# A change to a kernel

A Trainium2 kernel in Tile. Each change is traced through the code before it is run; then its result is given, and at the end why.

## The inputs

From the reference program:

~~~python
D_MODEL = 1024
BATCH = 1
SEQ = 256
DEPTH = 2
CHUNK = 64
N_MIXERS = 2
D_FF = 2816
S5_WIDTH = D_MODEL
S5_GROUP_CH = 16
S5_GROUPS = S5_WIDTH // S5_GROUP_CH
S5_STATE = 64
DT_MIN = 0.001
DT_MAX = 0.1
GMLP_BLOCK = 128
GMLP_WIDTH = D_MODEL
GMLP_HEADS = 8
GMLP_HEAD_CH = GMLP_WIDTH // GMLP_HEADS
DN_ALPHA = (2.0 * DEPTH) ** 0.25
DN_BETA = (8.0 * DEPTH) ** -0.25
LN_EPS = 1e-5
N_S5_LAYERS = (DEPTH + 1) // 2
N_GMLP_LAYERS = DEPTH // 2
kernel_name = "hybrid_s5_gmlp_macaron_deepnorm"
~~~

The reference program's inputs, by name, type and shape:

~~~text
x: float32 [1, 256, 1024]
ln_g: float32 [2, 3, 1024]
ln_b: float32 [2, 3, 1024]
ffn_w_in: float32 [2, 2, 1024, 5632]
ffn_w_out: float32 [2, 2, 2816, 1024]
s5_w_in: float32 [1, 1024, 1024]
s5_a_re: float32 [1, 64, 64]
s5_a_im: float32 [1, 64, 64]
s5_log_dt: float32 [1, 64]
s5_b_re: float32 [1, 64, 64, 16]
s5_b_im: float32 [1, 64, 64, 16]
s5_c_re: float32 [1, 64, 16, 64]
s5_c_im: float32 [1, 64, 16, 64]
s5_d: float32 [1, 1024]
s5_w_glu: float32 [1, 1024, 1024]
s5_b_glu: float32 [1, 1024]
s5_w_out: float32 [1, 1024, 1024]
g_w_in: float32 [1, 1024, 2048]
g_b_in: float32 [1, 2048]
g_ln_g: float32 [1, 1024]
g_ln_b: float32 [1, 1024]
g_w_s: float32 [1, 8, 128, 128]
g_b_s: float32 [1, 8, 128]
g_w_out: float32 [1, 1024, 1024]
~~~

## The kernel

This version passes the check below. Parts that the changes do not touch are left out, as marked.

~~~python
import math
from contextlib import ExitStack
import concourse.bass as bass
import concourse.tile as tile
from concourse import mybir
from concourse.masks import make_identity
from concourse._compat import with_exitstack
F32 = mybir.dt.float32
F32R = mybir.dt.float32r
I32 = mybir.dt.int32
AF = mybir.ActivationFunctionType
ALU = mybir.AluOpType
PSUM = bass.MemoryType.PSUM
P = 128
D = 1024
KD = D // P
SEQ = 256
DFF = 2816
FC = 256
NCH = DFF // FC
ALPHA = math.sqrt(2.0)
EPS = 1e-5
HEADS = 8
PAIRS = 32
CT = 8
T = 4
NS = SEQ // T
TWO_PI = (6.28125, 0.0019350051879882812, 3.019916050561733e-07)
LN2 = (0.693359375, -2.12194440e-4)
ROUND = 1.5 * 2.0 ** 23
SUB = 2048
SUBS = (("ffn", 0, 0), ("s5", 0, 1), ("ffn", 0, 2), ("ffn", 1, 0), ("gmlp", 1, 1), ("ffn", 1, 2))
N_SPLIT = 5
N_RAW = 3
N_Q = 6
PREP_US = 1.4
class Stream:
    def __init__(self, nc, raw_pool, split_pool):
        self.nc, self.raw_pool, self.split_pool = nc, raw_pool, split_pool
        self.specs, self.raws, self.parts = [], {}, {}
        self.n_loaded = self.n_split = self.n_done = 0
        self.background = []
        self.limit = None
        self.early = lambda: None
        self.lazy = False
        self.unfinished = []
    def add(self, *parts):
        self.specs.append(parts)
        return len(self.specs) - 1
    def load(self):
        i = self.n_loaded
        raw = self.raw_pool.tile([P, SUB], F32, tag="raw", name=f"raw{i}")
        for dst, src in self.specs[i]:
            self.nc.sync.dma_start(out=dst(raw), in_=src)
        self.raws[i] = raw
        self.n_loaded += 1
    def next_block(self):
        i = self.n_split
        if i == self.n_loaded:
            self.load()
        raw = self.raws.pop(i)
        hi = self.split_pool.tile([P, SUB], F32R, tag="hi", name=f"hi{i}")
        lo = self.split_pool.tile([P, SUB], F32R, tag="lo", name=f"lo{i}")
        self.parts[i] = (hi, lo)
        self.n_split += 1
        return raw, hi, lo
    def finish(self):
        todo, self.unfinished = self.unfinished, []
        for f in todo:
            f()
    def split(self, pieces=1, eng=None):
        nc = self.nc
        if self.lazy:
# ... lines 74 to 84 left out
    def split_pieces(self, n):
        nc = self.nc
        raw, hi, lo = self.next_block()
        def piece(p):
            s = slice(p * SUB // n, (p + 1) * SUB // n)
            nc.scalar.copy(hi[:, s], raw[:, s])
            nc.vector.tensor_tensor(lo[:, s], raw[:, s], hi[:, s].bitcast(F32), op=ALU.subtract)
        return piece
    def split_slowly(self):
        nc = self.nc
        raw, hi, lo = self.next_block()
        nc.scalar.copy(hi, raw)
        def rest(p):
            s = slice(p, p + SUB // 2)
            nc.vector.tensor_tensor(lo[:, s], raw[:, s], hi[:, s].bitcast(F32), op=ALU.subtract)
            if p and self.n_loaded < len(self.specs):
                self.load()
        return [lambda p=p: rest(p) for p in (0, SUB // 2)]
    def fill(self):
        end = len(self.specs) if self.limit is None else self.limit
        while self.n_loaded < end and self.n_loaded - self.n_split + len(self.unfinished) < N_RAW:
            self.load()
    def tick(self, n=1, pieces=1, eng=None):
        self.finish()
        self.fill()
        while n and self.n_split < len(self.specs) and self.n_split - self.n_done < N_SPLIT:
            self.split(pieces, eng)
            self.fill()
            n -= 1
        if self.background:
            self.background.pop(0)()
    def get(self, i):
        while self.n_split <= i:
            assert self.n_split - self.n_done < N_SPLIT
            self.tick()
        if self.n_split - i <= len(self.unfinished):
            self.finish()
        return self.parts[i]
    def done(self, i):
        self.parts.pop(i)
        self.n_done += 1
@with_exitstack
def hybrid(ctx: ExitStack, tc: tile.TileContext, a: dict, out: bass.AP, subs=SUBS):
    nc = tc.nc
    pool = lambda name, bufs, **kw: ctx.enter_context(tc.tile_pool(name=name, bufs=bufs, **kw))
# ... lines 130 to 133 left out
    g_p = pool("g", 2)
# ... lines 135 to 139 left out
    ident = const.tile([P, P], F32, name="ident")
    make_identity(nc, ident)
    zero = const.tile([P, P], F32R, name="zero")
    nc.gpsimd.memset(zero.bitcast(F32), 0.0)
    mhalf = const.tile([P, 1], F32, name="mhalf")
    nc.gpsimd.memset(mhalf, -0.5)
    h = [const.tile([P, D], F32, name=f"h{t}") for t in range(2)]
    xt = xt_p.tile([P, 2, 2, KD, P], F32R, name="xt")
    xth, xtl = ([xt[:, t, j] for t in range(2)] for j in range(2))
    ws = Stream(nc, raw_p, split_p)
    def transpose_split(src, hi, lo, n, perm=False):
        ps = mm_p.tile([P, 512], F32, tag="mm", name="tps")
        for j in range(n):
            nc.tensor.transpose(ps[:, j * P:(j + 1) * P], src[:, j * P:(j + 1) * P], ident)
        v = ps[:, :n * P].rearrange("p (n t) -> p n t", n=n)
        if perm:
            v = v.rearrange("p n (k t) -> p n t k", t=T)
            hi, lo = (x.rearrange("p n (t k) -> p n t k", t=T) for x in (hi, lo))
        nc.scalar.copy(hi, v)
        nc.vector.tensor_tensor(lo, v, hi.bitcast(F32), op=ALU.subtract)
    def make_xt(t, perm=False, parts=range(2)):
        for g in parts:
            s = slice(4 * g, 4 * g + 4)
            transpose_split(h[t][:, 512 * g:512 * g + 512], xth[t][:, s], xtl[t][:, s], 4, perm)
    def mm3(ps, xh, xl, wh, wl, start, stop):
        nc.tensor.matmul(ps, xh, wh, start=start, stop=False)
        nc.tensor.matmul(ps, xh, wl, start=False, stop=False)
        nc.tensor.matmul(ps, xl, wh, start=False, stop=stop)
    def mm3t(ps, wh, wl, k, start, stop):
        xh, xl = (xt[:, :, j, k] for j in range(2))
        nc.tensor.matmul(ps, wh, xh, start=start, stop=False)
        nc.tensor.matmul(ps, wh, xl, start=False, stop=False)
        nc.tensor.matmul(ps, wl, xh, start=False, stop=stop)
    def load_ln(li, si, eng):
        g = ln_p.tile([P, D], F32, tag="gam", name="gam")
        b = ln_p.tile([P, D], F32, tag="bet", name="bet")
        eng.dma_start(out=g, in_=a["ln_g"][li, si:si + 1, :].broadcast_to([P, D]))
        eng.dma_start(out=b, in_=a["ln_b"][li, si:si + 1, :].broadcast_to([P, D]))
        return g, b
    def rstd_of(mv, eps):
        rstd = st_p.tile([P, 2], F32, tag="rstd", name="rstd")
        nc.gpsimd.tensor_scalar(rstd[:, 0:1], mv[:, 1:2], eps, 1.0, op0=ALU.add, op1=ALU.mult)
        nc.gpsimd.tensor_tensor(rstd[:, 1:2], rstd[:, 0:1], mhalf, op=ALU.pow)
        return rstd[:, 1:2]
    def normalize(dst, src, mv, rstd, g, b):
        for n in range(2):
            s = slice(512 * n, 512 * n + 512)
            nc.vector.scalar_tensor_tensor(src[:, s], in0=src[:, s], scalar=mv[:, 0:1], in1=g[:, s], op0=ALU.subtract, op1=ALU.mult)
        for n in range(2):
            s = slice(512 * n, 512 * n + 512)
            nc.vector.scalar_tensor_tensor(dst[:, s], in0=src[:, s], scalar=rstd, in1=b[:, s], op0=ALU.mult, op1=ALU.add)
    def layernorm_half(t, acc, n, hscale, sums=None):
        if sums is None:
            sums = (ln_p.tile([P, D], F32, tag="r", name="r", bufs=2), st_p.tile([P, 2, 6], F32, tag="bst", name="bst"))
        r, st = sums
        s = slice(512 * n, 512 * n + 512)
        nc.vector.scalar_tensor_tensor(r[:, s], in0=h[t][:, s], scalar=hscale, in1=acc, op0=ALU.mult, op1=ALU.add)
        nc.vector.bn_stats(st[:, n], r[:, s])
        return sums
    def layernorm(t, acc, gb, hscale, eps, sums):
        r, st = layernorm_half(t, acc[1], 1, hscale, sums)
        mv = st_p.tile([P, 2], F32, tag="mv", name="mv")
        nc.vector.bn_aggr(mv, st)
        normalize(h[t], r, mv, rstd_of(mv, eps), *gb)
    def add_cols(w, col, width):
        ids = []
        for kh in range(2):
            src = w[512 * kh:512 * kh + 512, col:col + width].rearrange("(k p) n -> p k n", p=P)
            ids.append(ws.add((lambda raw: raw.rearrange("p (k n) -> p k n", k=4), src)))
        return ids
    def add_rows(w, row):
        src = w[row:row + 256, :].rearrange("(k p) n -> p k n", p=P)
        return ws.add((lambda raw: raw.rearrange("p (k n) -> p k n", k=2), src))
    def in_mm(ids, t, ps, ks):
        for k in ks:
            wh, wl = ws.get(ids[k // 4])
            s = slice(512 * (k % 4), 512 * (k % 4) + 512)
            mm3(ps, xth[t][:, k], xtl[t][:, k], wh[:, s], wl[:, s], k == 0, k == KD - 1)
    def done(ids):
        for i in ids:
            ws.done(i)
    def new_acc():
        return [acc_p.tile([P, 512], F32, tag="acc", name="acc") for _ in range(2)]
# ... lines 223 to 273 left out
    def ffn(ids, li, si, first, last):
# ... lines 275 to 277 left out
        def new_gt(c, m):
            if (c, m) not in gts:
                gts[c, m] = gt_p.tile([P, 2, SEQ], F32R, tag="gt", name="gt")
            return gts[c, m]
        def finish_g():
            while pend:
                c, t, g = pend.pop(0)
                ps = mm_p.tile([P, 2, P], F32, tag="mm", name="tps")
                for m in range(2):
                    nc.tensor.transpose(ps[:, m], g[:, m * P:(m + 1) * P], ident)
                for m in range(2):
                    hi, lo = (new_gt(c, m)[:, j, P * t:P * t + P] for j in range(2))
                    nc.scalar.copy(hi, ps[:, m])
                    nc.vector.tensor_tensor(lo, ps[:, m], hi.bitcast(F32), op=ALU.subtract)
        def in_act(c, t, ps):
            sgg = g_p.tile([P, 2, FC], F32, tag="sgg", name="sgg")
            sg, g = sgg[:, 0], sgg[:, 1]
            nc.scalar.activation(sg, ps[:, :FC], AF.Silu)
            nc.vector.tensor_tensor(g, ps[:, FC:], sg, op=ALU.mult)
            pend.append((c, t, g))
        def step_in(c, t):
            ps = mm_p.tile([P, 512], F32, tag="mm", name="ips")
            in_mm(ids["in"][c], t, ps, range(4))
            if t:
                finish_g()
            ws.tick()
            in_mm(ids["in"][c], t, ps, range(4, KD))
            in_act(c, t, ps)
            if t == 1:
                done(ids["in"][c])
            ws.tick()
        def chunk_in(c):
            for m in range(2):
                ps = mm_p.tile([P, 2, SEQ], F32, tag="mm", name="ips")
# ... lines 312 to 326 left out
        def act_t(c, m, ps):
            sgg = g_p.tile([P, 2, SEQ], F32, tag="sgg", name="sgg")
            sg, g = sgg[:, 0], sgg[:, 1]
            x = new_gt(c, m)
            nc.scalar.activation(sg, ps[:, 0], AF.Silu)
            nc.vector.tensor_tensor(g, ps[:, 1], sg, op=ALU.mult)
            later.append((x, g))
        later = []
        def split_gt():
            while later:
                x, g = later.pop()
                nc.scalar.copy(x[:, 0], g)
                nc.vector.tensor_tensor(x[:, 1], g, x[:, 0].bitcast(F32), op=ALU.subtract)
        def start_in():
            ps = [mm_p.tile([P, 512], F32, tag="mm", name="ips") for _ in range(2)]
# ... lines 342 to 369 left out
        def mm_out(c, t, n, kt, ps):
            gh, gl = (gts[c, kt][:, j, P * t:P * t + P] for j in range(2))
            wh, wl = ws.get(ids["out"][c])
            s = slice(D * kt + 512 * n, D * kt + 512 * n + 512)
            mm3(ps, gh, gl, wh[:, s], wl[:, s], c == 0 and kt == 0, c == NCH - 1 and kt == 1)
        def step_out(c, t):
            if c == 0:
                acc[t] = new_acc()
            for kt in range(2):
                for n in range(2):
                    mm_out(c, t, n, kt, acc[t][n])
            if t == 1:
                ws.done(ids["out"][c])
            split_gt()
            ws.tick()
# ... lines 385 to 394 left out
        ws.lazy = True
# ... lines 396 to 402 left out
        ws.lazy = False
# ... lines 404 to 409 left out
        def mm(j, t, n, kt, ps):
            wh, wl = ws.get(ids[j])
            k = 2 * j + kt
            s = slice(D * kt + 512 * n, D * kt + 512 * n + 512)
            mm3(ps, *operand(k, t), wh[:, s], wl[:, s], k == 0, k == KD - 1)
# ... lines 415 to 421 left out
    def plan_gmlp():
        cols = [add_cols(a["g_w_in"][0], c, 512) for c in (1024, 1536, 0, 512)]
        return cols, [add_rows(a["g_w_out"][0], 256 * b) for b in range(4)]
    def load_gmlp(pool):
        row = lambda ap: ap.broadcast_to([P, ap.shape[-1]])
        b_v = pool.tile([P, D], F32, name="b_v")
        nc.gpsimd.dma_start(out=b_v, in_=row(a["g_b_in"][0:1, D:2 * D]))
        vg = pool.tile([P, D], F32, name="vg")
        nc.gpsimd.dma_start(out=vg, in_=row(a["g_ln_g"][0:1, :]))
        vb = pool.tile([P, D], F32, name="vb")
        nc.gpsimd.dma_start(out=vb, in_=row(a["g_ln_b"][0:1, :]))
        b_u = load_column(pool, a["g_b_in"][0, 0:D], "b_u")
        b_s = pool.tile([P, HEADS, P], F32, name="b_s")
        nc.gpsimd.dma_start(out=b_s.rearrange("p h i -> p (h i)"), in_=row(a["g_b_s"].rearrange("o h i -> o (h i)")))
        w_s = pool.tile([P, HEADS, P], F32, name="w_s")
        nc.gpsimd.dma_start(out=w_s, in_=a["g_w_s"][0].rearrange("h i j -> i h j"))
        w_st = pool.tile([P, HEADS, P], F32, name="w_st")
        return b_v, vg, vb, b_u, b_s, w_s, w_st
    def prepare_gmlp(par):
        w_s, w_st = par[5:]
        for q in range(2):
            ps = mm_p.tile([P, 512], F32, tag="mm", name="wps")
            for j in range(4):
                nc.tensor.transpose(ps[:, j * P:(j + 1) * P], w_s[:, 4 * q + j], ident)
            nc.scalar.copy(w_st[:, 4 * q:4 * q + 4], ps.rearrange("p (h i) -> p h i", h=4))
        nc.gpsimd.memset(w_st[64:128, :, 0:64], 0.0)
    def gmlp(plan, par, pool, li, si, first, last):
        cols, rows = plan
        b_v, vg, vb, b_u, b_s, _, w_st = par
        v = [pool.tile([P, D], F32, name=f"v{t}") for t in range(2)]
        u = [pool.tile([P, SEQ], F32, name=f"u{h}") for h in range(HEADS)]
        def step_v(c, t):
            ps = mm_p.tile([P, 512], F32, tag="mm", name="zps")
            in_mm(cols[c], t, ps, range(4))
            ws.tick()
            in_mm(cols[c], t, ps, range(4, KD))
            if t == 1:
                done(cols[c])
            ws.tick()
            return c, t, ps
        def act_v(c, t, ps):
            z = v[t][:, 512 * c:512 * c + 512]
            nc.vector.tensor_tensor(z, ps, b_v[:, 512 * c:512 * c + 512], op=ALU.add)
            nc.scalar.activation(z, z, AF.Gelu_apprx_tanh)
        def step_u(hd):
            ids = cols[2 + hd // 4]
            ps = mm_p.tile([P, SEQ], F32, tag="mm", name="zps")
            for k in range(KD):
                wh, wl = ws.get(ids[k // 4])
                s = slice(512 * (k % 4) + P * (hd % 4), 512 * (k % 4) + P * (hd % 4) + P)
                mm3t(ps, wh[:, s], wl[:, s], k, k == 0, k == KD - 1)
            nc.scalar.activation(u[hd], ps, AF.Gelu_apprx_tanh, bias=b_u[:, hd:hd + 1])
            if hd % 4 == 3:
                done(ids)
            ws.tick()
        def norm_v(t):
            st = st_p.tile([P, 2, 6], F32, tag="bst", name="bst")
            for n in range(2):
                nc.vector.bn_stats(st[:, n], v[t][:, 512 * n:512 * n + 512])
            mv = st_p.tile([P, 2], F32, tag="mv", name="mv")
            nc.vector.bn_aggr(mv, st)
            normalize(v[t], v[t], mv, rstd_of(mv, EPS), vg, vb)
        def spatial(hd):
            ps = mm_p.tile([P, 2, 2, P], F32, tag="mm", name="sps")
            for j in range(2):
                for t in range(2):
                    nc.tensor.matmul(ps[:, j, t], v[t][:, (hd + j) * P:(hd + j + 1) * P], w_st[:, hd + j], start=True, stop=True)
            for j in range(2):
                us = u[hd + j].rearrange("p (t i) -> p t i", t=2)
                x = g_p.tile([P, 2, P], F32, tag="sgg", name="x")
                nc.vector.tensor_tensor(x, ps[:, j], b_s[:, hd + j].unsqueeze(1).broadcast_to([P, 2, P]), op=ALU.add)
                nc.vector.tensor_tensor(us, us, x, op=ALU.mult)
        gated = []
        def split_g(hd):
            x = (gt_p if hd < 7 else g_p).tile([P, 2, SEQ], F32R, tag="gt" if hd < 7 else "sgg", name="gated")
            nc.scalar.copy(x[:, 0], u[hd])
            nc.vector.tensor_tensor(x[:, 1], u[hd], x[:, 0].bitcast(F32), op=ALU.subtract)
            gated.append(x)
# ... lines 500 to 515 left out
    def load_column(pool, src, name):
        t = pool.tile([P, CT], F32, name=name)
        with nc.allow_non_contiguous_dma(reason="1024 values, transposed"):
            nc.sync.dma_start(out=t, in_=src.rearrange("(j p) -> p j", p=P))
        return t
    def plan_s5():
        cols = [add_cols(a["s5_w_in"][0], c, 512) for c in (0, 512)]
        glu = [add_rows(a["s5_w_glu"][0], 256 * b) for b in range(4)]
        return cols, glu, [add_rows(a["s5_w_out"][0], 256 * b) for b in range(4)]
    def prepare_s5(sm, qp, dram):
        V, G, A = nc.vector, nc.gpsimd, nc.scalar
        MUL, ADD, SUB, MAX, MIN = ALU.mult, ALU.add, ALU.subtract, ALU.max, ALU.min
        small = lambda name: sm.tile([P, PAIRS], F32, tag="sm", name=name, bufs=8)
        both = lambda name: sm.tile([P, 2, PAIRS], F32, tag="pr", name=name, bufs=2)
        big = lambda name, shape: qp.tile(shape, F32, tag="q", name=name)
        over = lambda x, n: x.unsqueeze(len(x.shape)).broadcast_to([*x.shape, n])
        twice = lambda x: x.unsqueeze(1).broadcast_to([x.shape[0], 2, *x.shape[1:]])
        def tt(o, x, y, op, e=V):
            e.tensor_tensor(o, x, y, op=op)
            return o
        def ts(o, x, s1, op0, s2=None, op1=None, e=V):
            if op1 is None:
                s2, op1 = 1.0, MUL
            e.tensor_scalar(o, x, s1, s2, op0=op0, op1=op1)
            return o
        def stt(o, x, s, op0, y, op1):
            V.scalar_tensor_tensor(o, in0=x, scalar=s, in1=y, op0=op0, op1=op1)
            return o
        m4 = sm.tile([P, PAIRS], F32, name="m4")
        val = {}
        res = {"m4": m4, "sm": sm, "rows": dram.tile([CT, P, 2, 4, P], F32, name="rows"), "tc": dram.tile([CT, P, D], F32, name="tc"),
               "k": dram.tile([P, CT * 3 * 32], F32, name="kd"), "cf": dram.tile([P, T, 2 * PAIRS], F32, name="cf")}
        def cmul(o, x, y):
            p, q = both("p"), both("q")
            tt(p, x, twice(y[:, 0]), MUL)
            tt(q, x, twice(y[:, 1]), MUL)
            tt(o[:, 0], p[:, 0], q[:, 1], SUB)
            tt(o[:, 1], p[:, 1], q[:, 0], ADD)
        def loads():
            x = val["raw"] = big("s5a", [PAIRS, 4, P])
            for j, nm in enumerate(("s5_a_re", "s5_a_im")):
                G.dma_start(out=x[:, j], in_=a[nm][0].rearrange("(q g) p -> q (g p)", g=2))
            val["dt2"] = sm.tile([PAIRS, 2], F32, name="dt2")
            G.dma_start(out=val["dt2"], in_=a["s5_log_dt"][0].rearrange("(q g) -> q g", g=2))
            for j, nm in enumerate(("s5_d", "s5_b_glu")):
                G.dma_start(out=x[CT * j:CT * j + CT, 3], in_=a[nm][0].rearrange("(j p) -> j p", p=P))
        def turn_a():
            x = val["raw"]
            A.copy(x[:, 2].rearrange("q (g p) -> q g p", g=2), over(val["dt2"], 64))
            ps = mm_p.tile([P, 512], F32, tag="mm", name="aps")
# ... lines 566 to 575 left out
            dg = sm.tile([P, 2 * CT], F32, name="dg")
# ... lines 577 to 596 left out
        def angle():
            tt(val["ad"], val["aa"], twice(val["dt"]), MUL)
            th, n = val["ad"][:, 1], small("n")
            ts(n, th, 1.0 / (2.0 * math.pi), MUL, ROUND, ADD)
            ts(n, n, -ROUND, ADD)
            for part in TWO_PI:
                stt(th, n, -part, MUL, th, ADD)
            ts(th, th, 3.1415925, MIN, -3.1415925, MAX)
            z = val["zs"][0]
            A.activation(z[:, 0], th, AF.Sin, scale=0.5)
            A.activation(z[:, 1], th, AF.Sin)
# ... lines 608 to 638 left out
        def spread():
            G.dma_start(out=res["cf"], in_=val["cfs"].rearrange("p t r j -> p t (r j)"))
            for t in range(T):
                G.dma_start(out=val["cqs"][32 * t:32 * t + 32].rearrange("p s r j -> p s (r j)"),
                            in_=res["cf"][:, t].rearrange("(s p) x -> p s x", p=32))
            A.copy(val["bf"], val["cf"][T - 1])
        def seed(i):
            z, o = val["zs"][i], val["zs"][i + 1]
            sq, s = (sm.tile([P, *n, PAIRS], F32, tag=f"z{len(n)}", name="zq", bufs=1) for n in ((2,), ()))
            tt(sq, z, z, MUL, G)
            tt(o[:, 0], sq[:, 0], sq[:, 1], SUB, G)
            tt(o[:, 1], z[:, 0], z[:, 1], MUL, G)
            ts(o[:, 1], o[:, 1], 2.0, MUL, e=G)
            tt(sq, o, o, MUL, G)
            tt(s, sq[:, 0], sq[:, 1], ADD, G)
            ts(s, s, -0.5, MUL, 1.5, ADD, e=G)
            tt(o, o, twice(s), MUL, G)
        def base_table(level):
            if level == 0:
                val["base"] = ln_p.tile([P, 2, PAIRS, 16], F32, tag="gam", name="base")
# ... lines 659 to 664 left out
            t = sm.tile([P, 256], F32, tag="fm", name="bt", bufs=2)[:, 0:PAIRS * L].rearrange("p (q k) -> p q k", k=L)
            tt(oc, c, zc, MUL, G)
            tt(t, s, zn, MUL, G)
            tt(oc, oc, t, SUB, G)
            tt(os, c, zn, MUL, G)
            tt(t, s, zc, MUL, G)
            tt(os, os, t, ADD, G)
        def table(r, level):
            q = slice(8 * r, 8 * r + 8)
            if level == 4:
                val["tb"] = big("tb", [P, 2, 8, NS])
                A.copy(val["tb"][:, :, :, 0:16], val["base"][:, :, q])
            L, z, tb = 1 << level, val["zs"][level + 2], val["tb"]
            x = ln_p.tile([P, 2, 2, 8, 32], F32, tag="r", name="tx", bufs=2)[:, :, :, :, 0:L]
            for j in range(2):
                tt(x[:, j], tb[:, :, :, 0:L], twice(over(z[:, j, q], L)), MUL)
            tt(tb[:, 0, :, L:2 * L], x[:, 0, 0], x[:, 1, 1], SUB)
            tt(tb[:, 1, :, L:2 * L], x[:, 0, 1], x[:, 1, 0], ADD)
            if level == 5:
                for i in range(2):
                    nc.sync.dma_start(out=res["tc"][2 * r + i, :, 0:512].rearrange("p (j x) -> p j x", j=2),
                                in_=tb[:, :, 4 * i:4 * i + 4].rearrange("p j q k -> p j (q k)"))
        def load_b(part):
            bq = val["bq", part] = big("bq", [P, 2, 8, 4, 16])
            for j, nm in enumerate(("s5_b_re", "s5_b_im")):
                src = a[nm][0].rearrange("(q g) (b p) c -> g b p q c", g=2, b=2)
                for sq in range(4):
                    nc.sync.dma_start(out=bq[0:32, j, :, sq], in_=src[sq // 2, sq % 2][:, 8 * part:8 * part + 8])
        def copy_b(part, n):
            bq = val["bq", part]
            A.copy(bq[n:2 * n], bq[0:n])
        def clear_rows():
            val["s"] = ln_p.tile([P, 8, 4, 2, 16], F32, tag="bet", name="s")
            G.memset(val["s"], 0.0)
        def b_rows(j, part):
            h = slice(8 * part, 8 * part + 8)
            prod = ln_p.tile([P, 2, 8, 4, 16], F32, tag="r", name="prod", bufs=2)
            for i in range(2):
                tt(prod[:, i], val["bq", part][:, i], over(val["cq"][:, i ^ j, h], 16), MUL)
            for g in range(2):
                x = slice(2 * g, 2 * g + 2)
                tt(val["s"][:, :, x, g], prod[:, 0, :, x], prod[:, 1, :, x], (SUB, ADD)[j])
        def b_turn(j, part):
            w = big("w", [P, 8, P])
            V.transpose(w.rearrange("p j s -> p (j s)"), val["s"].rearrange("p j s g c -> p (j s g c)"))
            nc.sync.dma_start(out=res["rows"][2 * part:2 * part + 2, :, j].rearrange("t p q s -> p t q s"),
                        in_=w.rearrange("p (t q) s -> p t q s", t=2))
        def b_load():
            b = val["b"] = big("b", [P, 2, PAIRS, 16])
            for j, nm in enumerate(("s5_b_re", "s5_b_im")):
                nc.sync.dma_start(out=b[:, j], in_=a[nm][0].rearrange("(q g) p c -> (g p) q c", g=2))
        def pads(j):
            if j < 2:
                x = qp.tile([P, 2, PAIRS, 2, 16], F32, tag="c", name=f"cm{j}", bufs=2)
                val["c", 0, j], val["c", 1, j] = x[:, 0], x[:, 1]
                res["c", j] = x.rearrange("p d q g c -> p d q (g c)")
                G.memset(x, 0.0)
            else:
                val["bar"] = [ln_p.tile([P, PAIRS, 2, 16], F32, tag="r", name=f"bar{j}", bufs=2) for j in range(2)]
                for x in val["bar"]:
                    G.memset(x, 0.0)
        def pad(dst, src):
            for g in range(2):
                s = slice(64 * g, 64 * g + 64)
                A.copy(dst[s, :, g], src[s])
        def product(j, x, y, dst, signs):
            if "pq" not in val:
                val["pq"] = ln_p.tile([P, 2, PAIRS, 16], F32, tag="gam", name="pq")
            pq = val["pq"]
            tt(pq[:, 0], x[:, j], over(y[:, 0], 16), MUL)
            tt(pq[:, 1], x[:, 1 - j], over(y[:, 1], 16), MUL)
            tt(pq[:, 0], pq[:, 0], pq[:, 1], signs[j])
            pad(dst, pq[:, 0])
        def b_bar(j):
            product(j, val["b"], val["bf"], val["bar"][j], (SUB, ADD))
        def c_load(j):
            if j == 0:
                val["cz"] = big("cz", [P, 2, 16, 32])
            src = a[("s5_c_re", "s5_c_im")[j]][0].rearrange("(r e g) c (b p) -> g b e c r p", e=2, g=2, b=2)
            for sq in range(4):
                for e in range(2):
                    r = 32 * sq + 16 * e
                    nc.sync.dma_start(out=val["cz"][r:r + 16, j], in_=src[sq // 2, sq % 2, e])
        def c_turn():
            cc = val["cc"] = big("cc", [P, 2, PAIRS, 16])
            V.transpose(cc.rearrange("p j q c -> p (j q c)"), val["cz"].rearrange("p j r c -> p (j r c)"))
            A.mul(cc[:, 1], cc[:, 1], -1.0)
            for j in range(2):
                pad(val["c", 0, j], cc[:, j])
        def c_lam(d, j):
            if d > 1:
                val["c", d, j] = big("cl", [P, PAIRS, 2, 16])
                G.memset(val["c", d, j], 0.0)
            product(j, val["cc"], val["lam"][d], val["c", d, j], (ADD, SUB))
            if d > 1:
                s = 512 + 256 * (d - 2) + 128 * j
                nc.sync.dma_start(out=res["tc"][:, :, s:s + 128].rearrange("t p x -> p t x"),
                            in_=val["c", d, j].rearrange("p (t q) g c -> p t (q g c)", t=CT))
        def k_products(d):
            if d == 0:
                val["k"] = ln_p.tile([P, CT, 3, 32], F32, tag="bet", name="k")
            n = 2 if d == 0 else 1
            ps = mm_p.tile([P, CT, n, 32], F32, tag="mm", name="kps")
            for ct in range(CT):
                for j in range(2):
                    for q in range(4):
                        c = res["c", j] if d == 0 else val["c", d, j].rearrange("p q g c -> p q (g c)").unsqueeze(1)
                        nc.tensor.matmul(ps[32 * q:32 * q + 32, ct], val["bar"][j][:, 4 * ct + q].rearrange("p g c -> p (g c)"),
                                         c[:, :, 4 * ct + q], start=j == 0, stop=j == 1, tile_position=(0, 32 * q))
            A.copy(val["k"][:, :, d:d + n], ps)
            if d == 2:
                G.dma_start(out=res["k"], in_=val["k"].rearrange("p t d c -> p (t d c)"))
        work = []
        def add(first, cost, f, *args):
            work.append((first, cost, lambda: f(*args)))
        loads()
        ws.early = turn_a
        add(1, 2.4, lambda: exp(val["ldt"], "dt"))
        add(2, 1.0, angle)
        add(3, 2.4, lambda: exp(val["ad"][:, 0], "mag"))
        add(2, 0, load_b, 0)
        add(4, 1.3, lambdas)
# ... lines 787 to 796 left out
        for part in range(4):
            for j in range(2):
                add(10, 1.9, b_rows, j, part)
                add(10, 1.3, b_turn, j, part)
                if late:
                    add(10, 0, *late.pop(0))
                if part < 3:
                    add(10, 0, copy_b, part + 1, (32, 64)[j])
# ... lines 805 to 822 left out
        def tick():
            credit[0] = min(credit[0] + PREP_US, 1.5 * PREP_US)
            while work and work[0][0] <= ticks[0] and (credit[0] > 0.0 or work[0][1] == 0):
                _, cost, f = work.pop(0)
                credit[0] -= cost
                f()
            ticks[0] += 1
            if work:
                ws.background.insert(0, tick)
        ws.background.append(tick)
        return res
    def s5(plan, res, qp, li, si, first, last):
        cols, glu, rows = plan
        V, G = nc.vector, nc.gpsimd
        MUL, ADD, SUB = ALU.mult, ALU.add, ALU.subtract
        y = [ln_p.tile([P, 4, SEQ], F32, tag="r", name="y", bufs=2) for _ in range(2)]
        uu = [qp.tile([P, 16, 2, NS // 2], F32, tag="q", name="uu") for _ in range(2)]
        w = [qp.tile([P, 2, 4, P], F32, tag="q", name="w") for _ in range(2)]
        tcs = [qp.tile([P, D], F32, tag="q", name="tc") for _ in range(2)] + [ln_p.tile([P, D], F32, tag="gam", name="tc")]
        fm = [res["sm"].tile([P, 4, NS], F32, tag="fm", name="fm", bufs=2) for _ in range(2)]
        for x in fm:
            G.memset(x[:, :, 0:1], 0.0)
        buf, pend = {}, []
        def buffers():
            buf["yps"] = [mm_p.tile([P, 512], F32, tag="mm", name="yps")[:, 0:SEQ] for _ in range(2)]
        def early_buffers():
            t = [gt_p.tile([P, 2, 4, NS], F32, tag="gt", name="rot") for _ in range(7)]
            buf.update(p=t[0:2], v=t[2], s=t[3], o=t[4:6], h=t[6],
                       pps=[mm_p.tile([P, 2, 4, NS], F32, tag="mm", name="pps") for _ in range(2)])
        def step(c, t, mid=lambda: None):
            ps = acc_p.tile([P, 512], F32, tag="acc", name="ups")
            in_mm(cols[c], t, ps, range(4))
            mid()
            in_mm(cols[c], t, ps, range(4, KD))
            ut = g_p.tile([P, 512], F32, tag="sgg", name="ut")
            nc.scalar.copy(ut, ps)
            V.transpose(uu[c][:, :, t], ps.rearrange("p (q c) -> p q c", c=32))
            pend.append((c, t, ut))
            if t == 1:
                done(cols[c])
        def turn_u():
            c, t, ut = pend.pop(0)
            ps = acc_p.tile([P, 4, P], F32, tag="acc", name="tu")
            for j in range(4):
                nc.tensor.transpose(ps[:, j], ut[:, P * j:P * j + P], ident)
            dst = y[c].rearrange("p j (t h k) -> p j t h k", t=T, h=2)[:, :, :, t]
            nc.scalar.copy(dst, ps.rearrange("p j (t k) -> p j t k", t=T))
        def load_w(ct):
            nc.sync.dma_start(out=w[ct % 2], in_=res["rows"][ct])
        def load_tc(ct):
            nc.sync.dma_start(out=tcs[ct % 3], in_=res["tc"][ct])
        def factors(ct):
            m = res["m4"][:, 4 * ct:4 * ct + 4].unsqueeze(2).broadcast_to([P, 4, NS - 1])
            nc.scalar.copy(fm[ct % 2][:, :, 1:NS], m)
        def inject(ct):
            factors(ct)
            ps = buf["pps"][ct % 2]
            for j in range(2):
                for q in range(4):
                    rhs = uu[ct // 4][:, 4 * (ct % 4) + q].rearrange("p h k -> p (h k)")
                    nc.tensor.matmul(ps[:, j, q], w[ct % 2][:, j, q], rhs, start=True, stop=True)
        def turned(dst, src, ct):
            tab = tcs[ct % 3][:, 0:512].rearrange("p (j q k) -> p j q k", j=2, q=4)
            for j in range(2):
                V.tensor_tensor(dst[j], src, tab[:, j].unsqueeze(1).broadcast_to([P, 2, 4, NS]), op=MUL)
        def sums(dst, src, ops):
            c, s = src
            for j in range(2):
                x, z = (c[:, 0], s[:, 1]) if j == 0 else (c[:, 1], s[:, 0])
                G.tensor_tensor(dst[:, j], x, z, op=ops[j])
        def scan(ct):
            f = fm[ct % 2].rearrange("p q k -> p (q k)")
            for j in range(2):
                x, z = (buf[n][:, j].rearrange("p q k -> p (q k)") for n in "sv")
                V.tensor_tensor_scan(x, f, z, 0.0, op0=MUL, op1=ADD)
        def read_out(ct):
            x = buf["h"]
            ps = buf["yps"][ct % 2].rearrange("p (t k) -> p t k", t=T)
            u = y[ct // 4][:, ct % 4].rearrange("p (t k) -> p t k", t=T)
            c2 = tcs[ct % 3][:, 512:D].rearrange("p (d j q c) -> p d j q c", d=2, j=2, q=4)
            qs = [slice(32 * q, 32 * q + 32) for q in range(4)]
            for j in range(2):
                for q in range(4):
                    nc.tensor.matmul(ps[qs[q], T - 1], res["c", j][:, 0, 4 * ct + q], x[:, j, q], start=j == 0, stop=j == 1,
                                     tile_position=(0, 32 * q))
            for d in range(T - 1):
                for q in range(4):
                    nc.tensor.matmul(ps[qs[q], d:T - 1], kd[qs[q], ct, d], u[qs[q], 0:T - 1 - d], start=d == 0, stop=False,
                                     tile_position=(32 * q, 32 * q))
            for t in range(T - 1):
                for j in range(2):
                    for q in range(4):
                        c = res["c", j][:, 1, 4 * ct + q] if t == 0 else c2[:, t - 1, j, q]
                        nc.tensor.matmul(ps[qs[q], t, 1:NS], c, x[:, j, q, 0:NS - 1], start=False, stop=t == T - 2 and j == 1,
                                         tile_position=(0, 32 * q))
        def activate(ct):
            yc = y[ct // 4][:, ct % 4]
            V.scalar_tensor_tensor(yc, in0=yc, scalar=res["d"][:, ct:ct + 1], in1=buf["yps"][ct % 2], op0=MUL, op1=ADD)
            nc.scalar.activation(yc, yc, AF.Gelu_apprx_tanh)
            nc.scalar.copy(yx(ct, 0), yc.rearrange("p (t k) -> p t k", t=2))
        def yx(ct, j):
            return xt[:, :, j, ct]
        def split_y(ct):
            yc = y[ct // 4][:, ct % 4]
            G.tensor_tensor(yx(ct, 1), yc.rearrange("p (t k) -> p t k", t=2), yx(ct, 0).bitcast(F32), op=SUB)
        acc = []
        def open_gate():
            for _ in range(4):
                x = acc_p.tile([P, 2, 256], F32, tag="acc", name="gacc")
                nc.tensor.matmul(x.rearrange("p n t -> p (n t)"), zero, zero.unsqueeze(1).broadcast_to([P, 4, P]), start=True, stop=False)
                acc.append(x)
        def gate(ct, heads=range(CT)):
            wh, wl = ws.get(glu[ct // 2])
            yh, yl = (yx(ct, j) for j in range(2))
            for n in heads:
                s = slice(D * (ct % 2) + P * n, D * (ct % 2) + P * n + P)
                o = acc[n // 2][:, n % 2]
                nc.tensor.matmul(o, wh[:, s], yh, start=False, stop=False)
                nc.tensor.matmul(o, wh[:, s], yl, start=False, stop=False)
                nc.tensor.matmul(o, wl[:, s], yh, start=False, stop=ct == CT - 1 and n % 2 == 1)
            if ct % 2 and n == CT - 1:
                ws.done(glu[ct // 2])
        def half(n):
            return (buf["p"][0], buf["p"][1], buf["v"], buf["s"])[n // 2][:, n % 2].rearrange("p q k -> p (q k)")
        def tanh(n):
            nc.scalar.activation(half(n), acc[n // 2][:, n % 2], AF.Tanh, bias=res["bg"][:, n:n + 1], scale=0.5)
        def finish(n):
            x = half(n)
            z = buf["o"][n % 2][:, 0].rearrange("p q k -> p (q k)")
            V.scalar_tensor_tensor(z.rearrange("p (k t) -> p t k", t=T), in0=x.rearrange("p (t k) -> p t k", t=T), scalar=1.0,
                                   in1=y[n // 4][:, n % 4].rearrange("p (t k) -> p t k", t=T), op0=ADD, op1=MUL)
            z = z.rearrange("p (t k) -> p t k", t=2)
            if n < 3:
                V.tensor_copy(yx(n, 0), z)
            else:
                nc.scalar.copy(yx(n, 0), z)
            V.tensor_tensor(yx(n, 1), z, yx(n, 0).bitcast(F32), op=SUB)
        ws.limit = glu[-1] + 1
        for ct in range(2):
            load_w(ct)
        for ct in range(2):
            load_tc(ct)
        step(0, 0)
        step(1, 0)
        turn_u()
        make_xt(1, True)
        turn_u()
        step(0, 1)
        def start():
            early_buffers()
            inject(0)
            load_w(2)
            turned(buf["p"], buf["pps"][0], 0)
            sums(buf["v"], buf["p"], (ADD, SUB))
            turn_u()
            scan(0)
            turned(buf["o"], buf["s"], 0)
            sums(buf["h"], buf["o"], (SUB, ADD))
        step(1, 1, start)
        kd = ln_p.tile([P, CT, 3, 32], F32, tag="bet", name="kd")
        nc.sync.dma_start(out=kd.rearrange("p t d c -> p (t d c)"), in_=res["k"])
        load_tc(2)
        later = []
        slow = lambda: later.extend(ws.split_slowly())
        rest = lambda i: later.pop(0)() if later and i else None
        slow()
        buffers()
        for i in range(CT + 2):
            if i + 1 < CT:
                inject(i + 1)
            if i + 3 < CT:
                load_w(i + 3)
            if i == 1:
                turn_u()
                open_gate()
            if 0 < i < CT:
                turned(buf["p"], buf["pps"][i % 2], i)
            rest(i)
            if i == CT:
                gate(i - 2, range(CT // 2))
            if 0 <= i - 1 < CT:
                read_out(i - 1)
                if i + 2 < CT:
                    load_tc(i + 2)
            if 0 <= i - 2 < CT:
                gate(i - 2, range(CT // 2 if i == CT else 0, CT))
            if 0 < i < CT:
                sums(buf["v"], buf["p"], (ADD, SUB))
            if 0 < i < CT:
                scan(i)
            if i == CT - 1:
                activate(i - 1)
                split_y(i - 1)
            if 0 < i < CT:
                turned(buf["o"], buf["s"], i)
                sums(buf["h"], buf["o"], (SUB, ADD))
            if 0 <= i - 1 < CT and i != CT - 1:
                activate(i - 1)
                split_y(i - 1)
            rest(i)
            if i in (0, 1, 2, 3, 4, 5, 7):
                slow()
        while later:
            rest(1)
        ws.limit = None
        for n in range(CT):
            tanh(n)
        for n in range(CT):
            finish(n)
        gb = load_ln(li, si, nc.gpsimd)
        close_mixer(rows, li, si, lambda k, t: (xth[t][:, k], xtl[t][:, k]), gb, 2 * ALPHA, 4 * EPS, last)
    next_kind = {x[1:]: y[0] for x, y in zip(subs, subs[1:])}
    with tc.manual_schedule():
        plans = []
        for n, (kind, li, si) in enumerate(subs):
            if kind == "ffn":
                plans.append(plan_ffn(li, si // 2, n == 0))
            elif kind == "gmlp":
                plans.append(plan_gmlp())
            else:
                plans.append(plan_s5())
        kinds = [k for k, _, _ in subs]
        for n in range(2):
            s = slice(512 * n, 512 * n + 512)
            nc.sync.dma_start(out=h[0][:, s], in_=a["x"][0, 0:P, s])
        if kinds[0] != "ffn":
            nc.sync.dma_start(out=h[1], in_=a["x"][0, P:2 * P, :])
        ws.fill()
        if kinds[0] != "ffn":
            make_xt(0, kinds[0] == "s5")
        stack = None
        for n, (kind, li, si) in enumerate(subs):
            first, last = n == 0, n == len(subs) - 1
            nxt = kinds[n + 1] if kind == "ffn" and not last else kind
            if nxt != "ffn":
                if stack is None:
                    stack = ExitStack()
                    if nxt == "gmlp":
                        gm = stack.enter_context(tc.tile_pool(name="gm", bufs=1))
                        par = load_gmlp(gm)
                        ws.background += [lambda: None] * 12 + [lambda: prepare_gmlp(par)]
                    else:
                        sm = stack.enter_context(tc.tile_pool(name="sm", bufs=1))
                        qp = stack.enter_context(tc.tile_pool(name="qp", bufs=N_Q))
                        dr = stack.enter_context(tc.tile_pool(name="dr", bufs=1, space=bass.MemoryType.DRAM))
                        res = prepare_s5(sm, qp, dr)
            if kind == "s5" or kind == "gmlp":
                while ws.background:
                    ws.background.pop(0)()
            if kind == "ffn":
                ffn(plans[n], li, si, first, last)
            elif kind == "gmlp":
                gmlp(plans[n], par, gm, li, si, first, last)
            else:
                s5(plans[n], res, qp, li, si, first, last)
            if kind != "ffn":
                stack.close()
                stack = None
_INS = ["x", "ln_g", "ln_b", "ffn_w_in", "ffn_w_out", "s5_w_in", "s5_a_re", "s5_a_im", "s5_log_dt", "s5_b_re", "s5_b_im",
        "s5_c_re", "s5_c_im", "s5_d", "s5_w_glu", "s5_b_glu", "s5_w_out", "g_w_in", "g_b_in", "g_ln_g", "g_ln_b",
        "g_w_s", "g_b_s", "g_w_out"]
def kernel(**inputs):
# ... lines 1085 to 1089 left out
    for name in _INS:
        v = _np.ascontiguousarray(inputs[name])
        arrays[f"in_{name}"] = v
        aps[name] = nc.dram_tensor(f"in_{name}", v.shape, mybir.dt.from_np(v.dtype), kind="ExternalInput").ap()
    out = nc.dram_tensor("out_0", (1, SEQ, D), F32, kind="ExternalOutput").ap()
    with tile.TileContext(nc) as tc:
        hybrid(tc, aps, out)
    r = _run(nc, [arrays], core_ids=[0])
    return r.results[0]["out_0"]
~~~

## The check

Each version is built for the chip and then run in the instruction-level simulator with its race detector on. The run must end, and the outputs must be finite and agree with the reference within bounds. A version can fail by a data race, a semaphore race, a deadlock, NaN or inf, wrong values, a read of memory that it has not written, or a refusal by the build. The simulator fills memory that was never written with NaN and refuses most reads of bytes that still belong to an earlier tile. Tile gives a tile its slot at its first write; tiles of one tag take their slots in the order in which the code first writes them, while other ready work may be reordered; a deadlock over slots is found when the kernel is built.

## Change 1, to the kernel above

~~~diff
--- before.py
+++ after.py
@@ -847,12 +847,13 @@
             buf["yps"] = [mm_p.tile([P, 512], F32, tag="mm", name="yps")[:, 0:SEQ] for _ in range(2)]
         def early_buffers():
             t = [gt_p.tile([P, 2, 4, NS], F32, tag="gt", name="rot") for _ in range(7)]
-            buf.update(p=t[0:2], v=t[2], s=t[3], o=t[4:6], h=t[6],
+            buf.update(p=t[0:2], v=[t[2]], s=t[3], o=t[4:6], h=t[6],
                        pps=[mm_p.tile([P, 2, 4, NS], F32, tag="mm", name="pps") for _ in range(2)])
-        def step(c, t, mid=lambda: None):
+        def begin(c, t):
             ps = acc_p.tile([P, 512], F32, tag="acc", name="ups")
             in_mm(cols[c], t, ps, range(4))
-            mid()
+            return c, t, ps
+        def end(c, t, ps):
             in_mm(cols[c], t, ps, range(4, KD))
             ut = g_p.tile([P, 512], F32, tag="sgg", name="ut")
             nc.scalar.copy(ut, ps)
@@ -869,13 +870,13 @@
             nc.scalar.copy(dst, ps.rearrange("p j (t k) -> p j t k", t=T))
         def load_w(ct):
             nc.sync.dma_start(out=w[ct % 2], in_=res["rows"][ct])
-        def load_tc(ct):
-            nc.sync.dma_start(out=tcs[ct % 3], in_=res["tc"][ct])
+        def load_tc(ct, half):
+            s = slice(512 * half, 512 * half + 512)
+            nc.sync.dma_start(out=tcs[ct % 3][:, s], in_=res["tc"][ct, :, s])
         def factors(ct):
             m = res["m4"][:, 4 * ct:4 * ct + 4].unsqueeze(2).broadcast_to([P, 4, NS - 1])
             nc.scalar.copy(fm[ct % 2][:, :, 1:NS], m)
         def inject(ct):
-            factors(ct)
             ps = buf["pps"][ct % 2]
             for j in range(2):
                 for q in range(4):
@@ -893,7 +894,7 @@
         def scan(ct):
             f = fm[ct % 2].rearrange("p q k -> p (q k)")
             for j in range(2):
-                x, z = (buf[n][:, j].rearrange("p q k -> p (q k)") for n in "sv")
+                x, z = (b[:, j].rearrange("p q k -> p (q k)") for b in (buf["s"], buf["v"][ct % 2]))
                 V.tensor_tensor_scan(x, f, z, 0.0, op0=MUL, op1=ADD)
         def read_out(ct):
             x = buf["h"]
@@ -943,7 +944,7 @@
             if ct % 2 and n == CT - 1:
                 ws.done(glu[ct // 2])
         def half(n):
-            return (buf["p"][0], buf["p"][1], buf["v"], buf["s"])[n // 2][:, n % 2].rearrange("p q k -> p (q k)")
+            return (buf["p"][0], buf["p"][1], buf["v"][0], buf["s"])[n // 2][:, n % 2].rearrange("p q k -> p (q k)")
         def tanh(n):
             nc.scalar.activation(half(n), acc[n // 2][:, n % 2], AF.Tanh, bias=res["bg"][:, n:n + 1], scale=0.5)
         def finish(n):
@@ -957,73 +958,79 @@
             else:
                 nc.scalar.copy(yx(n, 0), z)
             V.tensor_tensor(yx(n, 1), z, yx(n, 0).bitcast(F32), op=SUB)
+        def forward(ct):
+            turned(buf["p"], buf["pps"][ct % 2], ct)
+            sums(buf["v"][ct % 2], buf["p"], (ADD, SUB))
+        def back(ct):
+            turned(buf["o"], buf["s"], ct)
+            sums(buf["h"], buf["o"], (SUB, ADD))
+        later = []
+        slow = lambda: later.extend(ws.split_slowly())
+        def rest(n):
+            for _ in range(min(n, len(later))):
+                later.pop(0)()
         ws.limit = glu[-1] + 1
         for ct in range(2):
             load_w(ct)
         for ct in range(2):
-            load_tc(ct)
-        step(0, 0)
-        step(1, 0)
-        turn_u()
+            load_tc(ct, 0)
+        end(*begin(0, 0))
+        x = begin(1, 0)
         make_xt(1, True)
         turn_u()
-        step(0, 1)
-        def start():
-            early_buffers()
-            inject(0)
-            load_w(2)
-            turned(buf["p"], buf["pps"][0], 0)
-            sums(buf["v"], buf["p"], (ADD, SUB))
-            turn_u()
-            scan(0)
-            turned(buf["o"], buf["s"], 0)
-            sums(buf["h"], buf["o"], (SUB, ADD))
-        step(1, 1, start)
+        slow()
+        end(*begin(0, 1))
+        end(*x)
+        early_buffers()
+        inject(0)
+        load_w(2)
+        rest(2)
+        factors(0)
+        forward(0)
+        turn_u()
+        slow()
+        x = begin(1, 1)
+        inject(1)
+        load_w(3)
+        turn_u()
+        rest(2)
+        end(*x)
+        buf["v"].append(g_p.tile([P, 2, 4, NS], F32, tag="sgg", name="rot"))
         kd = ln_p.tile([P, CT, 3, 32], F32, tag="bet", name="kd")
         nc.sync.dma_start(out=kd.rearrange("p t d c -> p (t d c)"), in_=res["k"])
-        load_tc(2)
-        later = []
-        slow = lambda: later.extend(ws.split_slowly())
-        rest = lambda i: later.pop(0)() if later and i else None
-        slow()
+        for ct in range(3):
+            load_tc(ct, 1)
+        load_tc(2, 0)
         buffers()
+        pieces = (2, 1, 1, 1, 1, 1, 1, 2, 2, 0)
         for i in range(CT + 2):
-            if i + 1 < CT:
-                inject(i + 1)
-            if i + 3 < CT:
-                load_w(i + 3)
-            if i == 1:
-                turn_u()
-                open_gate()
-            if 0 < i < CT:
-                turned(buf["p"], buf["pps"][i % 2], i)
-            rest(i)
-            if i == CT:
-                gate(i - 2, range(CT // 2))
+            if not later and pieces[i]:
+                slow()
             if 0 <= i - 1 < CT:
                 read_out(i - 1)
                 if i + 2 < CT:
-                    load_tc(i + 2)
+                    load_tc(i + 2, 1)
+            if i + 2 < CT:
+                inject(i + 2)
+                if i + 4 < CT:
+                    load_w(i + 4)
+            if i == 0:
+                turn_u()
+                open_gate()
             if 0 <= i - 2 < CT:
-                gate(i - 2, range(CT // 2 if i == CT else 0, CT))
-            if 0 < i < CT:
-                sums(buf["v"], buf["p"], (ADD, SUB))
-            if 0 < i < CT:
+                gate(i - 2)
+            if i + 1 < CT:
+                factors(i + 1)
+                forward(i + 1)
+            if i < CT:
                 scan(i)
-            if i == CT - 1:
+                back(i)
+                if i + 3 < CT:
+                    load_tc(i + 3, 0)
+            if 0 <= i - 1 < CT:
                 activate(i - 1)
                 split_y(i - 1)
-            if 0 < i < CT:
-                turned(buf["o"], buf["s"], i)
-                sums(buf["h"], buf["o"], (SUB, ADD))
-            if 0 <= i - 1 < CT and i != CT - 1:
-                activate(i - 1)
-                split_y(i - 1)
-            rest(i)
-            if i in (0, 1, 2, 3, 4, 5, 7):
-                slow()
-        while later:
-            rest(1)
+            rest(pieces[i])
         ws.limit = None
         for n in range(CT):
             tanh(n)
~~~

### Trace

1. The diff, hunk by hunk.
   - `early_buffers`: `v` becomes the list `[t[2]]`.
   - `step` is split into `begin` (acc tile, k 0-3) and `end` (k 4-7, `ut`, transpose into `uu`, `done`).
   - `load_tc` takes a half of 512 columns.
   - `inject` loses `factors`.
   - `scan` reads `buf["v"][ct % 2]`, and `half` uses `v[0]`.
   - New `forward`, `back`, and a counted `rest`.
   - New prologue: `slow()` runs before `cols` are finished, and a second v is taken from `g_p` tag `sgg`.
   - The loop is re-pipelined: inject i+2, forward i+1, scan i, read_out i-1, gate i-2, with `pieces` for splits.

2. Tag `sgg` has 2 slots (`g_p = pool("g", 2)`). `end(0,0)` writes ut0, and `turn_u` reads it. `end(0,1)` and `end(1,0)` fill two slots, the second reusing ut0's. The next two `turn_u` calls pop (0,1) and (1,0), freeing both. `end(1,1)` takes one, and the new v takes the other at its first write in `forward(1)`. The last `turn_u`, at i=0, pops (1,1). No later `sgg` tile appears in the loop. Size: [P,2,4,64] fp32 is 2048 bytes, equal to `sgg` [P,2,SEQ]. Closed.

3. Is `uu` complete before `inject`? `inject(0)` follows `end(0,0)` and `end(0,1)`, and `inject(1)` reads `uu[0]` too. `uu[1]` is first read by `inject(4)` at i=2, after `end(1,0)` and `end(1,1)`. y[0] gets t=0 and t=1 from the first two `turn_u`; y[1] from the third and fourth. `read_out(0)` runs at i=1, so it is covered.

4. Prologue operands. `begin(1,0)` reads xt half 0; `make_xt(1, True)` precedes `begin(0,1)`. `activate` overwrites xt from i=1 only, after every `in_mm`. The open (1,0) group has its own acc tile, so no other `first_mm` clears its bits: the Trainium skill on PSUM puts the zero region at the bank and quadrants written. The ffn's `new_acc` for two t shows four acc tiles in use; here (1,0), a `tu` and (0,1) are at most three before `open_gate` takes four.

5. Parity buffers.
   - pps: `forward(0)` reads pps[0], then at i=0 `inject(2)` rewrites it and `forward(1)` reads pps[1]. At i=1 `inject(3)` writes pps[1], after `forward(1)`. At i=5 `inject(7)` follows `forward(5)` of i=4.
   - w: `inject(0)`, load 2; `inject(1)`, load 3; at i=0 `inject(2)`, load 4. Right.
   - v: `forward(2)` at i=1 writes v[0] after `scan(0)` at i=0; at i=6 `forward(7)` writes v[1] after `scan(5)`.
   - fm: `factors(2)` at i=1 follows `scan(0)`. `factors(0)` is called explicitly.
   - s, o, h: `read_out(i-1)` precedes `back(i)` in the same trip, so h is still that of i-1.

   Tile inserts the waits on tile accesses, so program order is what counts.

6. tcs halves. Half 0 of 0 and 1 is loaded first; half 1 of 0, 1 and 2 and half 0 of 2 before the loop. Half 0 of 3 loads at i=0 after `back(0)`, read by `forward(3)` at i=2. Half 1 of 3 loads at i=1 after `read_out(0)`, read at i=4. Last: half 0 of 7 at i=4, after `back(4)`; half 1 of 7 at i=5, after `read_out(4)`. Every half is written before use and not overwritten early.

7. yps and the gate. `read_out(2)` at i=3 rewrites yps[0] after `activate(0)` at i=1. `gate(0)` at i=2 needs yx(0) from i=1, after `open_gate` at i=0. `gate(7)` runs at i=9 after `activate(7)` at i=8. Two pps and two yps are the four mm tiles already held together; `buffers()` comes after the prologue's transient mm use.

8. Split counts. Two `slow()` in the prologue, then at i=0, 1, 3, 5, 7, 8: eight, as before. `rest` leaves nothing: two pieces in each pair of trips 1-2, 3-4, 5-6, and two in i=7 and i=8. So `later` is empty after the loop.

9. Can the splits deadlock over slots? The number of blocks split on entry depends on left-out ffn lines; take it as E, with five slots suggested by `N_SPLIT`. In the earlier loop E=5 would give 13 splits with 7 done at the `slow()` ending i=7. Its ACT copy would wait for `gate(7)`, which needs the later ACT `activate(7)`. That version passes, so E is at most 4 under five slots.
   With E=4: first `slow()` gives 5 live; second 6-2=4; i=0 gives 7-4=3; i=1 4; i=3 9-4=5; i=5 10-5=5; i=7 11-6=5; i=8 12-7=5. Never six.

10. Does the early `slow()` hide an unfinished column block? If E were 3, it would split block 3 of `cols`, and its lo would be written by `rest(2)` only after `end(*x)` reads it. Likewise, if a lazy split were left in `unfinished`, `get(3)` would see n_split - i = 2 and not call `finish`. The deciding lines, `split` and the ffn's end, are left out. Against it: eight slow splits with E=4 cover exactly the 4 glu and 4 row blocks, and the s5 steps call no `tick`, which fits columns ready on entry. Left as a residual possibility.

11. glu blocks with E=4: glu0 is finished by the first `rest(2)` (used i=2), glu1 by the second (i=4), glu2 at i=0 (i=6), glu3 at i=2 (i=8). Each lo precedes its gate.

12. ACT neighbours: the hi copy at the head of a trip has a free slot by step 9, so `factors` and `activate` behind it are not blocked. `turned(p)` for ct+1 on VectorE waits only for PE and for GpSimd's earlier `sums`. No cycle. Operands keep their engines: `g_p` is SBUF, so GpSimd may write v[1], and no GpSimd instruction reads PSUM.

13. Weighing: the riskiest access is the early `slow()` beside unread column blocks; the count in step 9 fits five slots exactly, and the unseen entry state is the only doubt. The v[1] slot is closed by `turn_u` before it. No certain fault appears; the forecast is that it passes.

Verdict before the run: it passes the check (chance of passing: 77 in 100).

### Result

The version passed the check. It also gave the right result on a Trainium2 chip.

## Why change 1 passed

A near version read memory that it had not written, or went out of bounds:

~~~text
RuntimeError: Attempt to read data for sbuf tensor tc_2532 (id: 285) accessed memory that's potentially conflicting with
  - gam_2377 (line 174, id: 257)
~~~

From that version to this one:

~~~diff
--- before.py
+++ after.py
@@ -999,5 +999,5 @@
         kd = ln_p.tile([P, CT, 3, 32], F32, tag="bet", name="kd")
         nc.sync.dma_start(out=kd.rearrange("p t d c -> p (t d c)"), in_=res["k"])
-        for ct in range(2):
+        for ct in range(3):
             load_tc(ct, 1)
         load_tc(2, 0)
~~~

The split of `load_tc` is where the near version broke. `load_tc(ct, half)` now writes 512 of a tile's 1024 columns, so each table needs two loads. Columns 512 to 1023 are read by `read_out` through `c2 = tcs[ct % 3][:, 512:D]`.

Inside the loop, `load_tc(i + 2, 1)` runs only after `read_out(i - 1)`, first at i=1, so it begins with table 3. Half 1 of tables 0, 1 and 2 must therefore come from before the loop, and `for ct in range(3): load_tc(ct, 1)` supplies it.

The near version had `range(2)`. `tcs[2]` got only columns 0 to 511 from `load_tc(2, 0)`, and `read_out(2)` at i=3 read columns 512 to 1023, whose next write, `load_tc(5, 1)`, comes after it. That tile has tag `gam`. The message names a `tc` tile against `gam_2377`: likely `tcs[2]`, whose unwritten half still belonged to an earlier `gam` tile of the slot. The kernel before the change wrote all 1024 columns in one `load_tc(2)`.

The deciding rule comes from the check: the simulator refuses most reads of bytes that still belong to an earlier tile. The chip run of the passing version was right; the near version on a chip: not run.

The trace in hindsight. The forecast was right. Step 6 decided it: it counted "Half 1 of 0, 1 and 2" before the loop, which is what the near version lacked. Step 12 is false in "waits only for PE and for GpSimd's earlier `sums`": `turned` also reads `tcs[ct % 3][:, 0:512]`, so it waits for the `load_tc(ct, 0)` DMA too; for table 3 that is issued at i=0 and read at i=2, so no cycle follows. Steps 9, 10 and 11 rested on a guessed entry count E=4, and step 9 on five slots; `split` and the ffn's end are left out. The pass settles their doubt as to outcome: no slot deadlock and no unfinished column block. It does not show E itself. Step 13 ranked the early `slow()` as riskiest, above the halved table load.

To carry over. When a whole-tile load is split into halves issued at different points of a pipelined loop, list for each index and each half the load that writes it before its first read, above all the indices that the loop's own loads start after.
